# A change to a kernel

A Trainium2 kernel in Tile for eight cores. Each change is traced through the code before it is run; then its result is given, and at the end why.

## The inputs

From the reference program:

~~~python
D_MODEL = 1024
BATCH = 1
SEQ = 1024
DEPTH = 2
GRID_W = 64
CTX_LEN = 256
N_HEADS = 8
N_KV_HEADS = 2
HEAD_DIM = 64
GROUP = N_HEADS // N_KV_HEADS
ATTN_W = N_HEADS * HEAD_DIM
KV_W = N_KV_HEADS * HEAD_DIM
SHORT_W = 512
SHORT_K = 3
CONF_W = 512
CONF_K = 31
N_BRANCH = 3
Q_BLOCK = 128
ROPE_THETA = 10000.0
RMS_EPS = 1e-6
LN_EPS = 1e-5
SPLIT_SIZES = (ATTN_W, KV_W, KV_W, ATTN_W,
               SHORT_W, SHORT_W, SHORT_W, SHORT_W,
               CONF_W, CONF_W, CONF_W,
               N_BRANCH * D_MODEL)
D_IN = sum(SPLIT_SIZES)
K_LO = ATTN_W
V_HI = ATTN_W + 2 * KV_W
kernel_name = "hybrid_gqa_shortconv_conformer_dit_block"
_drawn_inputs = setup_float32
def setup_float32(seed: int = 0) -> dict:
    key = jax.random.key(0)
    ks = jax.random.split(key, 24)
    f32 = jnp.float32
    beta = (8.0 * DEPTH) ** -0.25
    def nrm(k, shape, scale):
        return jax.random.normal(k, shape, f32) * scale
    return {
        "x": nrm(ks[0], (BATCH, SEQ, D_MODEL), 1.0),
        "c": nrm(ks[1], (BATCH, D_MODEL), 1.0),
        "ctx": nrm(ks[2], (BATCH, CTX_LEN, D_MODEL), 1.0),
        "c_ctx": nrm(ks[3], (D_MODEL,), 1.0),
        "w_mod": nrm(ks[4], (DEPTH, D_MODEL, 3 * D_MODEL), D_MODEL ** -0.5),
        "b_mod": nrm(ks[5], (DEPTH, 3 * D_MODEL), 0.02),
        "w_in": nrm(ks[6], (DEPTH, D_MODEL, D_IN), D_MODEL ** -0.5),
        "q_gain": 1.0 + nrm(ks[7], (DEPTH, HEAD_DIM), 0.02),
        "k_gain": 1.0 + nrm(ks[8], (DEPTH, HEAD_DIM), 0.02),
        "w_proj_attn": nrm(ks[9], (DEPTH, ATTN_W, D_MODEL), beta * ATTN_W ** -0.5),
        "w_short_conv": nrm(ks[10], (DEPTH, SHORT_K, SHORT_W), SHORT_K ** -0.5),
        "w_proj_short": nrm(ks[11], (DEPTH, SHORT_W, D_MODEL), beta * SHORT_W ** -0.5),
        "w_conf_dw": nrm(ks[12], (DEPTH, CONF_K, CONF_W), CONF_K ** -0.5),
        "b_conf_dw": nrm(ks[13], (DEPTH, CONF_W), 0.02),
        "conf_ln_g": 1.0 + nrm(ks[14], (DEPTH, CONF_W), 0.02),
        "conf_ln_b": nrm(ks[15], (DEPTH, CONF_W), 0.02),
        "w_proj_conf": nrm(ks[16], (DEPTH, CONF_W, D_MODEL), beta * CONF_W ** -0.5),
        "b_proj_conf": nrm(ks[17], (DEPTH, D_MODEL), 0.02),
        "w_out": nrm(ks[18], (DEPTH, D_MODEL, D_MODEL), beta * D_MODEL ** -0.5),
        "post_ln_g": 1.0 + nrm(ks[19], (DEPTH, D_MODEL), 0.02),
        "post_ln_b": nrm(ks[20], (DEPTH, D_MODEL), 0.02),
    }
def setup_float32(seed=0):
    import zlib
    import numpy as np
    out = dict(_drawn_inputs(seed))
    spreads = {}
    factors = {'ctx': 8.0,
     'c_ctx': 6.027,
     'b_mod': 6.147,
     'q_gain': 8.0,
     'k_gain': 8.0,
     'b_conf_dw': 8.0,
     'conf_ln_g': 58.661,
     'conf_ln_b': 53.441,
     'b_proj_conf': 35.364}
    for name, (base, spread) in spreads.items():
        noise = np.random.default_rng([zlib.crc32(name.encode()), seed]).standard_normal(out[name].shape)
        drawn = base * np.exp(spread * noise) if base else spread * noise
        out[name] = __import__('jax').numpy.asarray(drawn.astype(out[name].dtype))
    for name, factor in factors.items():
        out[name] = (out[name] * factor).astype(out[name].dtype)
    return out
def setup_inputs():
    return {k: jnp.asarray(v).astype(jnp.bfloat16) for k, v in setup_float32(0).items()}
~~~

## The kernel

This version passes the check below. Parts that the changes do not touch are left out, as marked.

~~~python
import numpy as np
import ml_dtypes
import concourse.bass as bass
from concourse import mybir
from concourse.replica_groups import get_dma_mask_from_physical, logical_to_physical_core_id
from concourse.libnrt import PhysicalAddress
BF = mybir.dt.bfloat16
F32 = mybir.dt.float32
I32 = mybir.dt.int32
AF = mybir.ActivationFunctionType
OP = mybir.AluOpType
AX = mybir.AxisListType
GROUPS = [list(range(8))]
ALPHA = (2.0 * 2) ** 0.25
O_Q, O_KV, O_ZA, O_SB, O_SC, O_SH, O_ZS, O_CA, O_CG, O_ZC, O_G = (
    0, 512, 768, 1280, 1792, 2304, 2816, 3328, 3840, 4352, 4864)
KA, KVV, KC, KVC, KL, KW = 0, 256, 386, 450, 482, 546
def input_shard_spec():
    r = ("core_a", "core_b", "hbm")
    return {
        "x": (None, r, None),
        "ctx": (None, r, None),
        "w_mod": (None, None, r),
        "b_mod": (None, r),
    }
C_ID, C_PERM, C_1, C_MK, C_BLK, C_M32, C_N = 0, 128, 256, 259, 263, 265, 297
def _consts():
    p = np.arange(128)
# ... lines 29 to 31 left out
    for i in range(3):
        c[:, C_1 + i] = 1.0 / (512 << i)
    for i in range(4):
        c[i, C_MK + i] = -1.0
        c[64 + i, C_MK + i] = -1.0
    c[p, C_BLK + p // 64] = 0.5 / 64
    c[p, C_M32 + p % 32] = 1.0
    return c.astype(ml_dtypes.bfloat16)
def _rope():
    n = np.arange(1024)
    fr = 10000.0 ** (-np.arange(16) / 16.0)
    tab = np.zeros((8, 128, 256), np.float32)
    for f in range(128):
        d = f % 64
        pos = (n // 64) if d < 32 else (n % 64)
        ang = pos * fr[d % 16]
        sgn = -1.0 if (d % 32) < 16 else 1.0
        tab[:, f, 0:128] = np.cos(ang).reshape(8, 128)
        tab[:, f, 128:256] = (sgn * np.sin(ang)).reshape(8, 128)
    return tab
def kernel(tc, ins, outs):
    nc = tc.nc
    V, S, G, PE = nc.vector, nc.scalar, nc.gpsimd, nc.tensor
# ... lines 55 to 61 left out
    with st:
        P1 = st.enter_context(tc.sbuf_pool(name="persist", bufs=1))
        W2 = st.enter_context(tc.sbuf_pool(name="work2", bufs=2))
        WP = st.enter_context(tc.sbuf_pool(name="weights", bufs=1))
        PP = st.enter_context(tc.psum_pool(name="pproj", bufs=3))
        PS = st.enter_context(tc.psum_pool(name="patt", bufs=3))
        PO = st.enter_context(tc.psum_pool(name="pacc", bufs=2))
        RING = 12 * 8192
        ring = [0, 0]
        def wtile(shape):
            n = 2 * int(np.prod(shape[1:]))
            off = ring[1] if ring[1] + n <= RING else 0
            ring[0] += 1
            ring[1] = off + n
            i = ring[0]
            return WP.tile(shape, BF, name=f"w{i}", tag=f"w{i}", offset=off)
        chain = []
        mods = []
        def wdma(out_, in_, depth=3):
            h = out_.shape[1] // 2
            for a in (0, h):
                d = nc.sync.dma_start(out=out_[:, a:a + h], in_=in_[:, a:a + h])
                if len(chain) == 5:
                    tc.add_manual_dep(d.ins, mods[0].ins.name, mybir.DependencyInfo(mybir.DependencyClass.Sync, mybir.DependencyReason.DATA), reason="modulation first")
                if len(chain) >= depth:
                    tc.add_manual_dep(d.ins, chain[-depth].ins.name, mybir.DependencyInfo(mybir.DependencyClass.Sync, mybir.DependencyReason.DATA), reason="queue depth")
                chain.append(d)
        def pproj(dt=F32, n=512):
            return PP.tile([128, n], dt, name="pp", tag="pp")
        st.enter_context(tc.manual_schedule(engines={mybir.EngineType.PE}))
        c_rows = P1.tile([16, 128], BF, name="c_rows")
        b_rows = P1.tile([6, 128], BF, name="b_rows")
        nc.sync.dma_start(out=c_rows[0:8, :], in_=ins["c"][0].rearrange("(k p) -> k p", p=128))
        cst = P1.tile([128, C_N], BF, name="cst")
# ... lines 96 to 98 left out
        x_nat = P1.tile([128, 1024], BF, name="x_nat", tag="tA")
        ctx_nat = P1.tile([32, 1024], BF, name="ctx_nat", tag="tB")
# ... lines 101 to 106 left out
        prm = P1.tile([100, 128], BF, name="prm")
        row = 0
        R = {}
# ... lines 110 to 113 left out
        rope = P1.tile([128, 256], F32, name="rope")
        dwr = []
        for l in range(2):
            t = P1.tile([128, 128], BF, name=f"dwr{l}")
            V.memset(t[:], 0.0)
            dwr.append(t)
        def load_params_a():
            nc.sync.dma_start(out=rope[:], in_=rope_d[bass.ds(pid_s, 1)].squeeze(0))
        def load_params_b():
            row = 4
            for nm, n in (("w_short_conv", 24), ("b_conf_dw", 8), ("conf_ln_g", 8), ("conf_ln_b", 8),
                          ("b_proj_conf", 16), ("post_ln_g", 16), ("post_ln_b", 16)):
                src = ins[nm]
                src = src.rearrange("l k (c p) -> (l k c) p", p=128) if nm == "w_short_conv" else \
                    src.rearrange("l (c p) -> (l c) p", p=128)
                G.dma_start(out=prm[row:row + n, :], in_=src)
                R[nm] = row
                row += n
        def load_dwr(l):
            w = ins["w_conf_dw"][l]
            for j in range(4):
                nm_ = 8 if j < 3 else 7
                nc.sync.dma_start(out=dwr[l][0:16 * nm_, 32 * j:32 * j + 32],
                                  in_=w[bass.ds(j, nm_, 4), :].rearrange("m (a i) -> m a i", i=32))
        def wchunk_cols(l, col, n):
            t = wtile([128, 8, n])
            wdma(t[:, :, 0:n], ins["w_in"][l].rearrange("(k p) n -> p k n", p=128)[:, :, col:col + n])
            return t
        pc = pproj(BF, 1024)
        pw0 = PS.tile([128, 512], F32, name="pw", tag="ps")
        def heat0(n):
            for _ in range(n):
                PE.matmul(pw0[:, 0:256], ident, cst[:, 0:256], start=True, stop=True, skip_group_check=True)
        heat0(5)
        PE.transpose(pc[:, 0:16], c_rows[0:16, :], ident[0:16, 0:16])
        cth = P1.tile([128, 16], F32, name="cth")
        S.activation(cth[:], pc[:, 0:16], AF.Tanh, scale=0.5)
        csi0 = P1.tile([128, 16], F32, name="csi0")
        V.scalar_tensor_tensor(csi0[:], cth[:], 1.0, pc[:, 0:16], OP.add, OP.mult)
        csk = P1.tile([128, 8, 4], BF, name="csk")
# ... lines 154 to 157 left out
        bmT = P1.tile([128, 6], F32, name="bmT")
        modc = [P1.tile([128, 24, 2], F32, name=f"modc{l}") for l in range(2)]
        def mod_layer(l, wm):
# ... lines 161 to 169 left out
            snd = P1.tile([128, 3, 2], F32, name=f"mod_tx{l}")
# ... lines 171 to 173 left out
            with tc.collective(replica_groups=GROUPS, shared_outs=[dst], sems=1, stream="mod") as cc:
                (rs,) = cc.sems
                inc = cc.remote_dma_broadcast_einops(dst, snd[:].rearrange("p c v -> p (c v)"), remote_sem=rs, repeat="R p c -> S p R c")
                cc.wait_inc(rs, inc, acquire=[dst])
        def mod_cols(l):
            V.tensor_scalar(modc[l][:, 8:16, :], modc[l][:, 8:16, :], 1.0, None, OP.add)
            V.tensor_scalar(modc[l][:, 16:24, :], modc[l][:, 16:24, :], 0.5, None, OP.mult)
# ... lines 181 to 183 left out
        xT = P1.tile([128, 8, 160], BF, name="xT", tag="xT")
        axT = P1.tile([128, 8, 160], BF, name="axT")
# ... lines 186 to 198 left out
        prT = P1.tile([128, 100], F32, name="prT")
        shT = P1.tile([128, 24], BF, name="shT")
        hcb = P1.tile([128, 8], F32, name="hcb")
        hcg = P1.tile([128, 8], F32, name="hcg")
        def params_a():
            pd = pproj(BF, 1024)
            PE.transpose(pd[:, 0:4], prm[0:4, :], ident[0:4, 0:4])
            V.tensor_copy(prT[:, 0:4], pd[:, 0:4])
        def params_b():
            pd = pproj(BF, 1024)
            PE.transpose(pd[:, 0:100], prm[:], ident[0:100, 0:100])
            V.tensor_copy(prT[:, 4:100], pd[:, 4:100])
            a = R["w_short_conv"]
            V.tensor_scalar(shT[:], pd[:, a:a + 24], 0.5, None, OP.mult)
            V.tensor_scalar(hcb[:], prT[:, R["conf_ln_b"]:R["conf_ln_b"] + 8], 0.5, None, OP.mult)
            V.tensor_scalar(hcg[:], prT[:, R["conf_ln_g"]:R["conf_ln_g"] + 8], 0.5, None, OP.mult)
        params_a()
        mkf = P1.tile([128, 4], F32, name="mkf")
        V.tensor_copy(mkf[:], cst[:, C_MK:C_MK + 4])
        permf = P1.tile([128, 128], F32, name="permf")
        V.tensor_copy(permf[:], perm)
        qa = [P1.tile([128, 4, 160], BF, name=f"qa{g}") for g in range(2)]
        kvs = P1.tile([128, KW], BF, name="kvs")
        kvrx = P1.tile([128, 8, KW], BF, name="kvrx")
        vc = P1.tile([128, 2, 130], BF, name="vc")
# ... lines 224 to 232 left out
        hrx = P1.tile([128, 10, 256], BF, name="hrx")
        V.memset(hrx[:, 0, :], 0.0)
        V.memset(hrx[:, 9, :], 0.0)
        hs = P1.tile([128, 4, 64], BF, name="hs")
        V.memset(hs[:], 0.0)
        hp = P1.tile([128, 4, 224], BF, name="hp")
        V.memset(hp[:], 0.0)
        sp = P1.tile([128, 4, 164], BF, name="sp")
        load_params_b()
        def pcol(nm, l, i=0, n=None):
            nn = {"b_proj_conf": 8, "post_ln_g": 8, "post_ln_b": 8, "q_gain": 1, "k_gain": 1}.get(nm, 4)
            c0 = R[nm] + l * nn + i
            return prT[:, c0:c0 + (n or 1)]
        u = P1.tile([128, 8, 160], BF, name="u")
        ulo = P1.tile([128, 8, 32], BF, name="ulo")
        ah1 = P1.tile([128, 8, 128], BF, name="ah1")
        def warm(n, rhs, lhsT=None):
            pw = PS.tile([128, 512], F32, name="pw", tag="ps")
            w = int(np.prod(rhs.shape[1:]))
            o = pw[:, 0:w] if len(rhs.shape) == 2 else pw[:, 0:w].rearrange("p (a b) -> p a b", a=rhs.shape[1])
            for _ in range(n):
                PE.matmul(o, ident if lhsT is None else lhsT, rhs, start=True, stop=True, skip_group_check=True)
        def rsqrt(h, n, dsts, between=lambda: None):
            y = W2.tile([128, n], F32, name="nw_y", tag=f"nwy{n}")
            t = W2.tile([128, n], F32, name="nw_t", tag=f"nwt{n}")
            V.tensor_scalar(y[:].bitcast(I32), h.bitcast(I32), -0.5, float(0x5F3759DF - (1 << 22)), OP.mult, OP.add)
            between()
            for it in range(2):
                if n <= 2:
                    for c in range(n):
                        V.scalar_tensor_tensor(t[:, c:c + 1], y[:, c:c + 1], y[:, c:c + 1], h[:, c:c + 1], OP.mult, OP.mult)
                else:
                    V.tensor_tensor(t[:], y[:], y[:], OP.mult)
                    V.tensor_tensor(t[:], t[:], h, OP.mult)
                between()
                if it == 0:
                    V.scalar_tensor_tensor(y[:], t[:], 1.5, y[:], OP.subtract, OP.mult)
                else:
                    for d_ in dsts:
                        V.scalar_tensor_tensor(d_, t[:], 1.5, y[:], OP.subtract, OP.mult)
        def ln_cols(zt, zq, nk, ones, cx, heat=None):
            n = 2 if cx else 1
            nt = 160 if cx else 128
            pst = pproj()
            if heat:
                warm(heat[0], zq[:, 2:4, :])
            for a, src, on in ((0, zt, ones[0]), (n, zq, ones[1])):
                for c in range(n):
                    for k in range(nk):
                        PE.matmul(pst[:, a + c:a + c + 1], src[:, k, 32 * c:32 * c + 128], on, start=(k == 0), stop=(k == nk - 1))
            if heat:
                warm(heat[1], zq[:, 6:8, :])
            mn = W2.tile([128, n], F32, name="lnm", tag=f"lnm{n}")
            V.tensor_copy(mn[:], pst[:, 0:n])
            x = W2.tile([128, n], F32, name="lnx", tag=f"lnx{n}")
            V.scalar_tensor_tensor(x[:], mn[:], 0.5, mn[:], OP.mult, OP.mult)
            V.scalar_tensor_tensor(x[:], pst[:, n:2 * n], 0.5e-5, x[:], OP.add, OP.subtract)
            yb = W2.tile([128, 2, n], BF, name="lnyb", tag=f"lnyb{n}")
            rsqrt(x[:], n, [yb[:, 0, :]])
            V.tensor_tensor(yb[:, 1, :], mn[:], yb[:, 0, :], OP.mult)
            if heat:
                ab = ln_bcast(yb, n, nt)
                warm(heat[2], zq[:, 4:6, :], yb[:, 0, 0:1].to_broadcast([128, 128]))
                return lambda: ab
            return lambda: ln_bcast(yb, n, nt)
        def ln_bcast(yb, n, nt):
            pb = pproj()
            for i in range(2):
                for c in range(n):
                    PE.matmul(pb[:, nt * i + 128 * c:nt * i + 128 * c + (32 if c else 128)], yb[:, i, c:c + 1].to_broadcast([128, 128]),
                              ident[:, 96:128] if c else ident, start=True, stop=True)
            ab = W2.tile([128, 2, 160], BF, name="lnab", tag="lnab")
            S.activation(ab[:, :, 0:nt], pb[:, 0:2 * nt].rearrange("p (i n) -> p i n", n=nt), AF.Copy)
            return ab
        def make_D(l):
            pd = pproj(BF, 1024)
            PE.transpose(pd[:, 0:128], dwr[l][:], ident)
            wd = P1.tile([128, 128], BF, name="wd", tag="wd")
            V.tensor_scalar(wd[:], pd[:, 0:128], 0.5, None, OP.mult)
            D = P1.tile([128, 128, 32], BF, name="D", tag="D")
            mk = cst[:, C_M32:C_M32 + 32].unsqueeze(1)
            for i in range(4):
                G.tensor_tensor(D[:, 32 * i:32 * i + 32, :], wd[:, 32 * i:32 * i + 32].unsqueeze(2).to_broadcast([128, 32, 32]),
                                mk.to_broadcast([128, 32, 32]), OP.mult)
            return D
        def make_sg(l):
            sg = P1.tile([128, 12, 128], BF, name="sg", tag="sg")
            src = shT[:, 12 * l:12 * l + 12]
            G.affine_select(out=sg[:], in_=src.unsqueeze(2).to_broadcast([128, 12, 128]),
                            pattern=[[0, 12], [-1, 128]], compare_op=OP.is_equal, fill=0.0, base=0, channel_multiplier=1)
            return sg
        heat0(8)
        mod_cols(0)
        uc32 = P1.tile([128, 8, 32], F32, name="uc32")
# ... lines 327 to 336 left out
        def layer(l):
# ... lines 338 to 345 left out
            def mm(ps, w, n):
                for k in range(8):
                    PE.matmul(ps, w(k), u[:, k, 0:n], start=(k == 0), stop=(k == 7))
            def proj(w, cols, n):
                ps = pproj()
                v = ps[:, 0:len(cols) * n].rearrange("p (c n) -> p c n", n=n)
                for i, c in enumerate(cols):
                    mm(v[:, i, :], (lambda k: w[:, k, 128 * c:128 * c + 128]), n)
                return v
            def norm_stat(pv, n, cx):
                nn = 160 if cx else 128
                sq = W2.tile([128, 4, 160], BF, name="sq", tag="sq", bufs=1)
                S.activation(sq[:, 0:n, 0:nn], pv, AF.Square)
                nc_ = 4 * n if cx else 2 * n
                pss = PO.tile([128, 512], F32, name="pss", tag="po")
                for j in range(n):
                    PE.matmul(pss[:, 2 * j:2 * j + 2], sq[:, j, 0:128], blk2, start=True, stop=True)
                    if cx:
                        PE.matmul(pss[:, 2 * n + 2 * j:2 * n + 2 * j + 2], sq[:, j, 32:160], blk2, start=True, stop=True)
                x = W2.tile([128, 16], F32, name="ssx", tag="ssxc")
                V.tensor_scalar(x[:, 0:nc_], pss[:, 0:nc_], 0.5e-6, None, OP.add)
                y = W2.tile([128, 16], F32, name="ssy", tag="ssy")
                yhl = W2.tile([128, 2, 16], BF, name="yhl", tag="yhl")
                rsqrt(x[:, 0:nc_], nc_, [yhl[:, 0, 0:nc_], y[:, 0:nc_]])
                V.tensor_tensor(yhl[:, 1, 0:nc_], y[:, 0:nc_], yhl[:, 0, 0:nc_], OP.subtract)
                return yhl
            def norm_rope(pv, n, j0, ntot, yhl, cx, gain, sink):
                nn = 160 if cx else 128
                py = PO.tile([128, 512], F32, name="py", tag="po")
                yv = py[:, 0:n * nn].rearrange("p (c n) -> p c n", n=nn)
                for i in range(n):
                    for hl in range(2):
                        for c in range(2 if cx else 1):
                            for g in range(2):
                                col = 2 * ntot * c + 2 * (j0 + i) + g
                                PE.matmul(yv[64 * g:64 * g + 64, i, 128 * c:128 * c + (32 if c else 128)], yhl[:, hl, col:col + 1].to_broadcast([128, 64]),
                                          ident[:, 96:128] if c else ident, start=(hl == 0 and c == 0), stop=(hl == 1), skip_group_check=True)
                qdt = F32 if l == 0 else BF
                qn = W2.tile([128, n, nn], qdt, name="qn", tag="qn")
                V.scalar_tensor_tensor(qn[:], pv, gain, yv, OP.mult, OP.mult)
                return lambda: rope_stage(qn, n, ntot, sink)
            def rope_stage(qn, n, ntot, sink):
                pr = PO.tile([128, 512], F32, name="pr", tag="po")
                prv = pr[:, 0:n * 128].rearrange("p (c n) -> p c n", n=128)
                PE.matmul(prv, permf[:] if l == 0 else perm, qn[:, :, 0:128], start=True, stop=True)
                t1 = W2.tile([128, n, 128], F32, name="rt1", tag="rt", bufs=3)
                cosb = rope[:, 0:128].unsqueeze(1).to_broadcast([128, n, 128])
                sinb = rope[:, 128:256].unsqueeze(1).to_broadcast([128, n, 128])
                (V if ntot == 1 else G).tensor_tensor(t1[:], qn[:, :, 0:128], cosb, OP.mult)
                t2 = W2.tile([128, n, 128], F32, name="rt2", tag="rt", bufs=3)
                V.tensor_tensor(t2[:], prv, sinb, OP.mult)
                sink(t1, t2, qn)
# ... lines 398 to 414 left out
            def ksink(t1, t2, qn):
                V.tensor_tensor(kvs[0:64, 0:128], t1[0:64, 0, :], t2[0:64, 0, :], OP.add)
                V.tensor_tensor(kvs[64:128, 128:256], t1[64:128, 0, :], t2[64:128, 0, :], OP.add)
                for g in range(2):
                    b = slice(64 * g, 64 * g + 64)
                    V.tensor_copy(kvs[b, KC + 32 * g:KC + 32 * g + 32], qn[b, 0, 128:160])
                    if l == 0:
                        V.tensor_tensor(kvs[b, KL + 32 * g:KL + 32 * g + 32], qn[b, 0, 128:160], kvs[b, KC + 32 * g:KC + 32 * g + 32], OP.subtract)
            qraw = P1.tile([128, 4, 160], F32, name="qraw")
            def q_proj(h):
                ps = pproj()
                v = ps[:, 0:2 * nt].rearrange("p (c n) -> p c n", n=nt)
                for i in range(2):
                    j = 2 * h + i
                    for k in range(8):
                        for g in range(2):
                            PE.matmul(v[64 * g:64 * g + 64, i, :], w_q[:, k, 256 * g + 64 * j:256 * g + 64 * j + 64], u[:, k, 0:nt], start=(k == 0), stop=(k == 7))
                qe = S.activation(qraw[:, 2 * h:2 * h + 2, 0:nt], v, AF.Copy)
            def qsink(j0):
                def f(t1, t2, qn):
                    jj = slice(j0, j0 + 2)
                    V.tensor_tensor(qa[0][0:64, jj, 0:128], t1[0:64], t2[0:64], OP.add)
                    G.tensor_tensor(qa[1][64:128, jj, 0:128], t1[64:128], t2[64:128], OP.add)
                    if l == 0:
                        V.tensor_copy(qa[0][0:64, jj, 128:160], qn[0:64, :, 128:160])
                        G.tensor_copy(qa[1][64:128, jj, 128:160], qn[64:128, :, 128:160])
                return f
            kraw = P1.tile([128, 1, 160], F32, name="kraw")
# ... lines 443 to 451 left out
            def conf_g(h):
                pg = proj(w_cg, [2 * h, 2 * h + 1], nt)
                tg = W2.tile([128, 2, 160], BF, name="tg", tag="ev", bufs=3)
                te = S.activation(tg[:, :, 0:nt], pg, AF.Tanh, scale=0.5)
                tgs[h] = tg
                if l == 0 and h == 1:
                    ax = S.activation(axT[:], xT[:], AF.Copy, scale=ALPHA)
                    tc.add_manual_dep(ax.ins, te.ins.name, mybir.DependencyInfo(mybir.DependencyClass.Sync, mybir.DependencyReason.DATA), reason="not needed yet")
            def conf_a(h):
                tg = tgs[h]
                pa = proj(w_ca, [2 * h, 2 * h + 1], nt)
                V.scalar_tensor_tensor(hp[:, 2 * h:2 * h + 2, 15:143], tg[:, :, 0:128], 1.0, pa[:, :, 0:128], OP.add, OP.mult)
                if l == 0:
                    V.scalar_tensor_tensor(hp[:, 2 * h:2 * h + 2, 173:205], tg[:, :, 128:160], 1.0, pa[:, :, 128:160], OP.add, OP.mult)
# ... lines 466 to 486 left out
            W = {}
            def short_a(h):
                if h == 0:
                    W["sc"] = wchunk_cols(l, O_SC, 512)
                pg = proj(W["sc"], [2 * h, 2 * h + 1], nt)
                tg = W2.tile([128, 2, 160], BF, name="tg2", tag="tg2")
                S.activation(tg[:, :, 0:nt], pg, AF.Copy)
                W["tg", h] = tg
            def short_b(h):
                if h == 0:
                    W["sh"] = wchunk_cols(l, O_SH, 512)
                pa = proj(W["sh"], [2 * h, 2 * h + 1], nt)
                tg = W["tg", h]
                V.tensor_tensor(sp[:, 2 * h:2 * h + 2, 1:129], tg[:, :, 0:128], pa[:, :, 0:128], OP.mult)
                if l == 0:
                    V.tensor_tensor(sp[:, 2 * h:2 * h + 2, 131:163], tg[:, :, 128:160], pa[:, :, 128:160], OP.mult)
# ... lines 503 to 521 left out
            gt = P1.tile([128, 24, 160], BF, name="gt", tag="gt")
            def gate_unit(q, h):
                if h == 0:
                    W["g", q] = wchunk_cols(l, O_G + 512 * q, 512)
                pg = proj(W["g", q], [2 * h, 2 * h + 1], nt)
                S.activation(gt[:, 4 * q + 2 * h:4 * q + 2 * h + 2, 0:nt], pg, AF.Tanh, scale=0.5)
            def silu_unit(col, name, h):
                if h == 0:
                    W[name] = wchunk_cols(l, col, 512)
                    W[name + "t"] = P1.tile([128, 4, 160], BF, name=name, tag=name)
                t = W[name + "t"]
                pz = proj(W[name], [2 * h, 2 * h + 1], nt)
                th = W2.tile([128, 2, 160], BF, name="th", tag="ev", bufs=3)
                S.activation(th[:, :, 0:nt], pz, AF.Tanh, scale=0.5)
                V.scalar_tensor_tensor(t[:, 2 * h:2 * h + 2, 0:nt], th[:, :, 0:nt], 1.0, pz, OP.add, OP.mult)
            nv = 190 if l == 0 else 128
            hw = nv + 28
            H = [P1.tile([128, 4, 218], BF, name=f"H{q}") for q in range(4)]
            hc2 = P1.tile([128, 4, 160], BF, name="hc2")
            hq = P1.tile([128, 4, 160], BF, name="hq")
            def halo_in():
# ... lines 543 to 553 left out
                for q in range(4):
                    for j in range(4):
                        d_, s_ = H[q][32 * j:32 * j + 32, :, 0:hw], hp[32 * q:32 * q + 32, :, j:j + hw]
                        (V if j < 2 else G).tensor_copy(d_, s_)
            def conv_unit(c):
                Dv = W["D"][:].rearrange("p (m c q) i -> p m c q i", m=8, q=4)
                pcv = pproj()
                for m_ in range(8):
                    for q in range(4):
                        PE.matmul(pcv[32 * q:32 * q + 32, 0:nv], Dv[:, m_, c, q, :], H[q][:, c, 4 * m_:4 * m_ + nv], start=(m_ == 0), stop=(m_ == 7), tile_position=(0, 32 * q))
                b_ = pcol("b_conf_dw", l, c)
                V.tensor_scalar(hc2[:, c, 0:128], pcv[:, 0:128], b_, None, OP.add)
                if l == 0:
                    V.tensor_scalar(hc2[:, c, 128:160], pcv[:, 158:190], b_, None, OP.add)
                V.tensor_tensor(hq[:, c, 0:nt], hc2[:, c, 0:nt], hc2[:, c, 0:nt], OP.mult)
            def conf_ln():
                W["cln"] = ln_cols(hc2, hq, 4, (cst[:, C_1:C_1 + 1], cst[:, C_1 + 1:C_1 + 2]), cxq)
            def conf_ln2():
                ab = W["cln"]()
                hn = hc2
                V.tensor_tensor(hn[:, :, 0:nt], hc2[:, :, 0:nt], ab[:, 0:1, 0:nt].to_broadcast([128, 4, nt]), OP.mult)
                V.tensor_tensor(hn[:, :, 0:nt], hn[:, :, 0:nt], ab[:, 1:2, 0:nt].to_broadcast([128, 4, nt]), OP.subtract)
                s1 = P1.tile([128, 4, 160], BF, name="s1", tag="s1")
                for c in range(4):
                    th = W2.tile([128, 160], BF, name="thc", tag="thc")
                    S.activation(th[:, 0:nt], hn[:, c, 0:nt], AF.Tanh, scale=hcg[:, 4 * l + c:4 * l + c + 1], bias=hcb[:, 4 * l + c:4 * l + c + 1])
                    yy = W2.tile([128, 160], BF, name="yyc", tag="yyc")
                    V.tensor_scalar(yy[:, 0:nt], hn[:, c, 0:nt], pcol("conf_ln_g", l, c), pcol("conf_ln_b", l, c), OP.mult, OP.add)
                    V.scalar_tensor_tensor(s1[:, c, 0:nt], th[:, 0:nt], 1.0, yy[:, 0:nt], OP.add, OP.mult)
                W["s1"] = s1
            yb = P1.tile([128, 4, 160], BF, name="yb")
            yc = P1.tile([128, 4, 160], BF, name="yc")
            ya = P1.tile([128, 4, 160], BF, name="ya")
            def yc_unit():
                V.scalar_tensor_tensor(yc[:, :, 0:nt], W["s1"][:, :, 0:nt], 0.25, W["szct"][:, :, 0:nt], OP.mult, OP.mult)
            def sb_unit(h):
                if h == 0:
                    W["sb"] = wchunk_cols(l, O_SB, 512)
                pb = proj(W["sb"], [2 * h, 2 * h + 1], nt)
                ss = W["szst"]
                V.tensor_tensor(ss[:, 2 * h:2 * h + 2, 0:nt], pb, ss[:, 2 * h:2 * h + 2, 0:nt], OP.mult)
            nv2 = 162 if l == 0 else 128
            def short_conv(h):
                ss = W["szst"]
                pcv = pproj()
                pv = pcv[:, 0:2 * nv2].rearrange("p (c n) -> p c n", n=nv2)
                for i in range(2):
                    c = 2 * h + i
                    for k in range(3):
                        PE.matmul(pv[:, i, :], W["sg"][:, 4 * k + c, :], sp[:, c, k:k + nv2], start=(k == 0), stop=(k == 2))
                V.tensor_tensor(yb[:, 2 * h:2 * h + 2, 0:128], pv[:, :, 0:128], ss[:, 2 * h:2 * h + 2, 0:128], OP.mult)
                if l == 0:
                    V.tensor_tensor(yb[:, 2 * h:2 * h + 2, 128:160], pv[:, :, 130:162], ss[:, 2 * h:2 * h + 2, 128:160], OP.mult)
            wos = []
            def load_wo():
                for h in range(2):
                    wo = wtile([128, 8, 512])
                    wdma(wo[:], ins["w_out"][l].rearrange("(k p) n -> p k n", p=128)[:, :, 512 * h:512 * h + 512])
                    wos.append(wo)
            def gate_wo():
                gr = P1.tile([128, 2, 512], BF, name="gr", tag="tA")
                gbf = P1.tile([128, 8], BF, name="gbf")
                V.tensor_copy(gbf[:].unsqueeze(2), modc[1][:, 16:24, 0:1])
                for h in range(2):
                    pg = pproj()
                    for i in range(4):
                        PE.matmul(pg[:, 128 * i:128 * i + 128], gbf[:, 4 * h + i:4 * h + i + 1].to_broadcast([128, 128]), ident, start=True, stop=True)
                    S.activation(gr[:, h, :], pg[:], AF.Copy)
                W["gr"] = gr
            def gate_wo_piece(i):
                h, k = i // 4, 2 * (i % 4)
                w_ = wos[h][:, k:k + 2, :]
                V.tensor_tensor(w_, w_, W["gr"][:, h, :].unsqueeze(1).to_broadcast([128, 2, 512]), OP.mult)
            def mod_next():
                wm1 = wtile([128, 8, 384])
                wdma(wm1[:, :, 0:384], ins["w_mod"][1].rearrange("(k p) n -> p k n", p=128))
                mod_layer(1, wm1)
                load_dwr(1)
            def U(f, *a):
                return lambda: f(*a)
            def seq(*fs):
                def run():
                    for f in fs:
                        f()
                return run
# ... lines 639 to 651 left out
            def fl(n=1):
                for _ in range(n):
                    if fill:
                        fill.pop(0)()
            def ctx_v():
                vcc = W2.tile([128, 8, 32], BF, name="vcc", tag="vcc", bufs=1)
                V.tensor_copy(vcc[:], kvrx[:, :, KVC:KVC + 32])
                pt_ = pproj(BF, 1024)
                for i in range(2):
                    PE.transpose(pt_[:, 128 * i:128 * i + 128], vcc[:, 4 * i:4 * i + 4, :].rearrange("p a b -> p (a b)"), ident)
                for t in range(2):
                    S.activation(vc[:, t, :].rearrange("p (g d) -> p g d", g=2)[:, :, 0:64], pt_[:, 128 * t:128 * t + 128].rearrange("p (g d) -> p g d", g=2), AF.Copy)
            fl(4 if last else 2)
            mx = W2.tile([128, 8, 3], F32, name="mx", tag="mx")
            for j in range(4):
                for q in range(2):
                    for g in range(2):
                        lo = 64 * g
                        ps = PS.tile([128, 512], F32, name="ps", tag="ps")
# ... lines 671 to 676 left out
            for jp in range(2):
                for g in range(2):
                    lo = 64 * g
                    ps = PS.tile([128, 512], F32, name="ps", tag="ps")
# ... lines 681 to 685 left out
            m = W2.tile([128, 8], BF, name="m", tag="m")
            V.tensor_reduce(m[:], mx[:], AX.X, OP.max)
            if l == 0:
                mc = W2.tile([32, 8], BF, name="mc", tag="mc")
                for jp in range(2):
                    for g in range(2):
                        lo = 64 * g
                        ps = PS.tile([128, 512], F32, name="ps", tag="ps")
# ... lines 694 to 699 left out
            for g in range(2):
                a0 = 64 - 64 * g
                pm = PS.tile([128, 512], F32, name="ps", tag="ps")[a0:a0 + 4, 0:160]
# ... lines 703 to 712 left out
            pog = [PO.tile([128, 512], F32, name="po", tag="po") for g in range(2)]
            steps = [(r, g) for r in range(10) for g in range(2)]
            pts = {}
            def score(r, g):
                ps = PS.tile([128, 512], F32, name="ps", tag="ps")
# ... lines 718 to 725 left out
                pt = W2.tile([128, 512], BF, name="pt", tag="pt", bufs=4)
                S.activation(pt[:], ps[:], AF.Exp, scale=0.125)
                pts[r, g] = pt
            def pvmm(r, g):
                pt = pts.pop((r, g))
                rhs = kvrx[:, r, KVV + 65 * g:KVV + 65 * g + 65] if r < 8 else vc[:, r - 8, 65 * g:65 * g + 65]
                for j in range(4):
                    PE.matmul(pog[g][:, 65 * j:65 * j + 65], pt[:, 128 * j:128 * j + 128], rhs, start=(r == 0 and j == 0), stop=(r == 9), skip_group_check=True)
# ... lines 734 to 739 left out
            if l == 0:
                ptc = []
                for t in range(2):
                    ps = PS.tile([128, 512], F32, name="ps", tag="ps")
# ... lines 744 to 748 left out
                    pt = W2.tile([128, 512], BF, name="pt", tag="pt", bufs=4)
# ... lines 750 to 755 left out
            oN = P1.tile([128, 8, 64], BF, name="oN")
            for g in range(2):
                pv = pog[g][:, 0:260].rearrange("p (j d) -> p j d", d=65)
                rec = W2.tile([128, 4], F32, name="rec", tag="rec")
                V.reciprocal(rec[:].unsqueeze(2), pv[:, :, 64:65])
                V.tensor_tensor(oN[:, 4 * g:4 * g + 4, :], pv[:, :, 0:64], rec[:].unsqueeze(2).to_broadcast([128, 4, 64]), OP.mult)
            if l == 0:
                oNc = P1.tile([32, 8, 64], BF, name="oNc")
                for g in range(2):
                    poc = PS.tile([128, 512], F32, name="ps", tag="ps")
# ... lines 766 to 769 left out
                    rec = W2.tile([128, 4], F32, name="rec", tag="rec")
# ... lines 771 to 781 left out
            mg = P1.tile([128, 8, 160], BF, name="mg")
            def br(b, w, yv, d0):
# ... lines 784 to 788 left out
                mt = W2.tile([128, 2, 160], BF, name="mt", tag="mt", bufs=5)
                g_ = gt[:, 8 * b + d0:8 * b + d0 + 2, 0:nt]
                if b == 2:
                    cb = W2.tile([128, 2, 160], BF, name="cb", tag="ev", bufs=3)
# ... lines 793 to 799 left out
            pT = PO.tile([128, 1024], BF, name="pT", tag="po")
# ... lines 801 to 803 left out
            if l == 0:
                pT2 = PO.tile([128, 1024], BF, name="pT2", tag="po")
# ... lines 806 to 817 left out
            if not last:
                mod_cols(1)
                AB = P1.tile([128, 4, 8], F32, name="AB")
# ... lines 821 to 824 left out
                agb = P1.tile([128, 2, 8], F32, name="agb")
                V.tensor_scalar(agb[:, 0, :], pcol("post_ln_g", 0, 0, 8), ALPHA, None, OP.mult)
                V.tensor_scalar(agb[:, 1, :], pcol("post_ln_b", 0, 0, 8), ALPHA, None, OP.mult)
                z = P1.tile([128, 8, 160], BF, name="z")
                zq = P1.tile([128, 8, 160], BF, name="zq", tag="xT")
                def wo_one(d):
                    v = pproj()[:, 0:nt]
                    for k in range(8):
                        PE.matmul(v, wos[d // 4][:, k, 128 * (d % 4):128 * (d % 4) + 128], mg[:, k, 0:nt], start=(k == 0), stop=(k == 7))
                    return v
                def wo_mm(d0, ks, v=None):
                    if v is None:
                        v = pproj()[:, 0:2 * nt].rearrange("p (c n) -> p c n", n=nt)
                    for i in range(2):
                        d = d0 + i
                        for k in ks:
                            PE.matmul(v[:, i, :], wos[d // 4][:, k, 128 * (d % 4):128 * (d % 4) + 128], mg[:, k, 0:nt], start=(k == 0 and i == 0), stop=(k == 7), skip_group_check=True)
                    return v
                for d0 in range(0, 8, 2):
                    if d0 == 0:
                        pow_ = [wo_mm(0, range(6)), wo_mm(2, range(6))]
                        wo_mm(0, range(6, 8), pow_[0])
                        wo_mm(2, range(6, 8), pow_[1])
                    v = pow_[d0 // 2] if d0 < 4 else wo_mm(d0, range(8)) if d0 < 6 else None
                    vs = [v[:, 0, :], v[:, 1, :]] if v is not None else [wo_one(d0), wo_one(d0 + 1)]
                    for i in range(2):
                        d = d0 + i
                        V.scalar_tensor_tensor(z[:, d, 0:128], vs[i][:, 0:128], modc[0][:, 16 + d, 0:1], axT[:, d, 0:128], OP.mult, OP.add)
                        V.scalar_tensor_tensor(z[:, d, 128:160], vs[i][:, 128:160], modc[0][:, 16 + d, 1:2], axT[:, d, 128:160], OP.mult, OP.add)
                        if d0 == 6:
                            S.activation(zq[:, d, :], z[:, d, :], AF.Square)
                    if d0 < 6:
                        S.activation(zq[:, d0:d0 + 2, :], z[:, d0:d0 + 2, :], AF.Square)
                pst = pproj()
                def stat(src, col, on, ks):
                    for c in range(2):
                        for k in ks:
                            PE.matmul(pst[:, col + c:col + c + 1], src[:, k, 32 * c:32 * c + 128], on, start=(k == 0 and col + c == 0), stop=(k == 7), skip_group_check=True)
                o1, o2 = cst[:, C_1 + 1:C_1 + 2], cst[:, C_1 + 2:C_1 + 3]
                stat(z, 0, o1, range(6))
                stat(zq, 2, o2, range(6))
                stat(z, 0, o1, range(6, 8))
                mb = W2.tile([128, 2], BF, name="lnmb", tag="lnmb", bufs=1)
                S.activation(mb[:], pst[:, 0:2], AF.Copy)
                stat(zq, 2, o2, range(6, 8))
                pbm, pbr = pproj(), pproj()
                def bcast(pb, src):
                    for c in range(2):
                        PE.matmul(pb[:, 128 * c:128 * c + (32 if c else 128)], src[:, c:c + 1].to_broadcast([128, 128]), ident[:, 96:128] if c else ident, start=True, stop=True)
                bcast(pbm, mb)
                warm(11, zq[:, 6:8, :])
                mn = W2.tile([128, 2], F32, name="lnm", tag="lnm2")
                V.tensor_copy(mn[:], pst[:, 0:2])
                x = W2.tile([128, 2], F32, name="lnx", tag="lnx2")
                V.scalar_tensor_tensor(x[:], mn[:], 0.5, mn[:], OP.mult, OP.mult)
                V.scalar_tensor_tensor(x[:], pst[:, 2:4], 0.5e-5, x[:], OP.add, OP.subtract)
                ab = W2.tile([128, 2, 160], BF, name="lnab", tag="lnab")
                S.activation(ab[:, 1, :], pbm[:, 0:160], AF.Copy)
                zn = z
                cx_, lt = slice(128, 160), slice(0, 128)
                G.tensor_tensor(z[:, :, cx_], z[:, :, cx_], ab[:, 1:2, cx_].to_broadcast([128, 8, 32]), OP.subtract)
                subs = list(range(8))
                def sub():
                    if subs:
                        k = subs.pop(0)
                        V.tensor_tensor(z[:, k, lt], z[:, k, lt], ab[:, 1, lt], OP.subtract)
                yb = W2.tile([128, 2], BF, name="lnyb", tag="lnyb2")
                rsqrt(x[:], 2, [yb[:]], between=sub)
                while subs:
                    sub()
                bcast(pbr, yb)
                S.activation(ab[:, 0, :], pbr[:, 0:160], AF.Copy)
                warm(9, zq[:, 4:6, :], yb[:, 0:1].to_broadcast([128, 128]))
                G.tensor_tensor(z[:, :, cx_], z[:, :, cx_], ab[:, 0:1, cx_].to_broadcast([128, 8, 32]), OP.mult)
                for op_, a_ in ((OP.mult, AB[:, 2, :]), (OP.add, AB[:, 3, :])):
                    dst = u if op_ == OP.add else z
                    G.tensor_tensor(dst[:, :, cx_], z[:, :, cx_], a_.unsqueeze(2).to_broadcast([128, 8, 32]), op_)
                for k in range(0, 8, 2):
                    V.tensor_tensor(zn[:, k:k + 2, lt], z[:, k:k + 2, lt], ab[:, 0:1, lt].to_broadcast([128, 2, 128]), OP.mult)
                for d in range(8):
                    if d in (0, 1, 3, 5):
                        S.activation(u[:, d, lt], zn[:, d, lt], AF.Identity, scale=AB[:, 0, d:d + 1], bias=AB[:, 1, d:d + 1])
                    else:
                        V.tensor_scalar(u[:, d, lt], zn[:, d, lt], AB[:, 0, d:d + 1], AB[:, 1, d:d + 1], OP.mult, OP.add)
                pend.append((zn, agb))
            else:
                gb = P1.tile([128, 2, 1024], BF, name="gb", tag="D")
                S.dma_start(out=gb[:, 0, :], in_=ins["post_ln_g"][1:2, :].to_broadcast([128, 1024]))
                S.dma_start(out=gb[:, 1, :], in_=ins["post_ln_b"][1:2, :].to_broadcast([128, 1024]))
                bst = P1.tile([128, 3, 6], F32, name="bst")
                pos = {}
                for n_, (a, b) in enumerate(((0, 512), (512, 896), (896, 1024))):
                    po = (PO if n_ < 2 else PS).tile([128, 512], F32, name="po", tag="po" if n_ < 2 else "ps")
# ... lines 918 to 927 left out
                COLS = ((0, 256), (256, 640), (640, 1024))
                fo = P1.tile([128, 1024], BF, name="fo", tag="tB")
                fr = WP.tile([128, 7 * 1024], BF, name="fr", tag="fr", offset=ring[1] if ring[1] + 14336 <= RING else 0)
                ftb = P1.tile([128, 1024], F32, name="ftb", tag="gt")
                with tc.manual_schedule(engines={mybir.EngineType.DVE, mybir.EngineType.PE}):
                    mv = P1.tile([128, 2], F32, name="mv")
                    V.bn_aggr(mv[:], bst[:].rearrange("p a b -> p (a b)"))
                    x = P1.tile([128, 1], F32, name="fx")
                    V.tensor_scalar(x[:], mv[:, 1:2], 0.5, 0.5e-5, OP.mult, OP.add)
                    def norm_mul(a, b):
                        V.scalar_tensor_tensor(ftb[:, a:b], pos[a, b] if (a, b) in pos else pos[a], mv[:, 0:1], gb[:, 0, a:b], OP.subtract, OP.mult)
                    y = P1.tile([128, 1], F32, name="fy")
                    pieces = [(0, 128), (128, 256), (256, 384)]
                    rsqrt(x[:], 1, [y[:]], between=lambda: norm_mul(*pieces.pop(0)) if pieces else None)
                    def norm_add(a, b):
                        V.scalar_tensor_tensor(fo[:, a:b], ftb[:, a:b], y[:], gb[:, 1, a:b], OP.mult, OP.add)
                    norm_add(0, 256)
                    norm_mul(384, 512)
                    norm_mul(512, 640)
                    norm_add(256, 640)
                    norm_mul(640, 896)
                    norm_mul(896, 1024)
                    norm_add(640, 1024)
                G.memset(fr[:].bitcast(F32), 0.0)
# ... lines 952 to 954 left out
                        def phys(r):
                            return logical_to_physical_core_id(arm.logical - me + r, arm.node_id_4, trn_type="TRN2")
# ... lines 957 to 975 left out
~~~

## The check

Each version is built for the chip and then run in the instruction-level simulator with its race detector on. The run must end, and the outputs must be finite and agree with the reference within bounds. A version can fail by a data race, a semaphore race, a deadlock, NaN or inf, wrong values, a read of memory that it has not written, or a refusal by the build. The simulator fills memory that was never written with NaN and refuses most reads of bytes that still belong to an earlier tile. Tile gives a tile its slot at its first write; tiles of one tag take their slots in the order in which the code first writes them, while other ready work may be reordered; a deadlock over slots is found when the kernel is built.

## Change 1, to the kernel above

~~~diff
--- before.py
+++ after.py
@@ -34,7 +34,7 @@
     for i in range(4):
         c[i, C_MK + i] = -1.0
         c[64 + i, C_MK + i] = -1.0
-    c[p, C_BLK + p // 64] = 0.5 / 64
+    c[p, C_BLK + p // 64] = 1.0 / 64
     c[p, C_M32 + p % 32] = 1.0
     return c.astype(ml_dtypes.bfloat16)
 def _rope():
@@ -252,24 +252,10 @@
             o = pw[:, 0:w] if len(rhs.shape) == 2 else pw[:, 0:w].rearrange("p (a b) -> p a b", a=rhs.shape[1])
             for _ in range(n):
                 PE.matmul(o, ident if lhsT is None else lhsT, rhs, start=True, stop=True, skip_group_check=True)
-        def rsqrt(h, n, dsts, between=lambda: None):
-            y = W2.tile([128, n], F32, name="nw_y", tag=f"nwy{n}")
-            t = W2.tile([128, n], F32, name="nw_t", tag=f"nwt{n}")
-            V.tensor_scalar(y[:].bitcast(I32), h.bitcast(I32), -0.5, float(0x5F3759DF - (1 << 22)), OP.mult, OP.add)
-            between()
-            for it in range(2):
-                if n <= 2:
-                    for c in range(n):
-                        V.scalar_tensor_tensor(t[:, c:c + 1], y[:, c:c + 1], y[:, c:c + 1], h[:, c:c + 1], OP.mult, OP.mult)
-                else:
-                    V.tensor_tensor(t[:], y[:], y[:], OP.mult)
-                    V.tensor_tensor(t[:], t[:], h, OP.mult)
-                between()
-                if it == 0:
-                    V.scalar_tensor_tensor(y[:], t[:], 1.5, y[:], OP.subtract, OP.mult)
-                else:
-                    for d_ in dsts:
-                        V.scalar_tensor_tensor(d_, t[:], 1.5, y[:], OP.subtract, OP.mult)
+        mhalf = P1.tile([128, 16], F32, name="mhalf")
+        V.memset(mhalf[:], -0.5)
+        def rsqrt(dst, x, n):
+            G.tensor_tensor(dst, x, mhalf[:, 0:n], OP.pow)
         def ln_cols(zt, zq, nk, ones, cx, heat=None):
             n = 2 if cx else 1
             nt = 160 if cx else 128
@@ -285,10 +271,10 @@
             mn = W2.tile([128, n], F32, name="lnm", tag=f"lnm{n}")
             V.tensor_copy(mn[:], pst[:, 0:n])
             x = W2.tile([128, n], F32, name="lnx", tag=f"lnx{n}")
-            V.scalar_tensor_tensor(x[:], mn[:], 0.5, mn[:], OP.mult, OP.mult)
-            V.scalar_tensor_tensor(x[:], pst[:, n:2 * n], 0.5e-5, x[:], OP.add, OP.subtract)
+            V.tensor_tensor(x[:], mn[:], mn[:], OP.mult)
+            V.scalar_tensor_tensor(x[:], pst[:, n:2 * n], 1e-5, x[:], OP.add, OP.subtract)
             yb = W2.tile([128, 2, n], BF, name="lnyb", tag=f"lnyb{n}")
-            rsqrt(x[:], n, [yb[:, 0, :]])
+            rsqrt(yb[:, 0, :], x[:], n)
             V.tensor_tensor(yb[:, 1, :], mn[:], yb[:, 0, :], OP.mult)
             if heat:
                 ab = ln_bcast(yb, n, nt)
@@ -363,10 +349,11 @@
                     if cx:
                         PE.matmul(pss[:, 2 * n + 2 * j:2 * n + 2 * j + 2], sq[:, j, 32:160], blk2, start=True, stop=True)
                 x = W2.tile([128, 16], F32, name="ssx", tag="ssxc")
-                V.tensor_scalar(x[:, 0:nc_], pss[:, 0:nc_], 0.5e-6, None, OP.add)
+                V.tensor_scalar(x[:, 0:nc_], pss[:, 0:nc_], 1e-6, None, OP.add)
                 y = W2.tile([128, 16], F32, name="ssy", tag="ssy")
                 yhl = W2.tile([128, 2, 16], BF, name="yhl", tag="yhl")
-                rsqrt(x[:, 0:nc_], nc_, [yhl[:, 0, 0:nc_], y[:, 0:nc_]])
+                rsqrt(y[:, 0:nc_], x[:, 0:nc_], nc_)
+                V.tensor_copy(yhl[:, 0, 0:nc_], y[:, 0:nc_])
                 V.tensor_tensor(yhl[:, 1, 0:nc_], y[:, 0:nc_], yhl[:, 0, 0:nc_], OP.subtract)
                 return yhl
             def norm_rope(pv, n, j0, ntot, yhl, cx, gain, sink):
@@ -567,7 +554,7 @@
                     V.tensor_scalar(hc2[:, c, 128:160], pcv[:, 158:190], b_, None, OP.add)
                 V.tensor_tensor(hq[:, c, 0:nt], hc2[:, c, 0:nt], hc2[:, c, 0:nt], OP.mult)
             def conf_ln():
-                W["cln"] = ln_cols(hc2, hq, 4, (cst[:, C_1:C_1 + 1], cst[:, C_1 + 1:C_1 + 2]), cxq)
+                W["cln"] = ln_cols(hc2, hq, 4, (cst[:, C_1:C_1 + 1], cst[:, C_1:C_1 + 1]), cxq)
             def conf_ln2():
                 ab = W["cln"]()
                 hn = hc2
@@ -860,38 +847,33 @@
                     for c in range(2):
                         for k in ks:
                             PE.matmul(pst[:, col + c:col + c + 1], src[:, k, 32 * c:32 * c + 128], on, start=(k == 0 and col + c == 0), stop=(k == 7), skip_group_check=True)
-                o1, o2 = cst[:, C_1 + 1:C_1 + 2], cst[:, C_1 + 2:C_1 + 3]
+                o1 = cst[:, C_1 + 1:C_1 + 2]
                 stat(z, 0, o1, range(6))
-                stat(zq, 2, o2, range(6))
+                stat(zq, 2, o1, range(6))
                 stat(z, 0, o1, range(6, 8))
                 mb = W2.tile([128, 2], BF, name="lnmb", tag="lnmb", bufs=1)
                 S.activation(mb[:], pst[:, 0:2], AF.Copy)
-                stat(zq, 2, o2, range(6, 8))
+                stat(zq, 2, o1, range(6, 8))
                 pbm, pbr = pproj(), pproj()
                 def bcast(pb, src):
                     for c in range(2):
                         PE.matmul(pb[:, 128 * c:128 * c + (32 if c else 128)], src[:, c:c + 1].to_broadcast([128, 128]), ident[:, 96:128] if c else ident, start=True, stop=True)
                 bcast(pbm, mb)
-                warm(11, zq[:, 6:8, :])
+                warm(5, zq[:, 6:8, :])
                 mn = W2.tile([128, 2], F32, name="lnm", tag="lnm2")
                 V.tensor_copy(mn[:], pst[:, 0:2])
                 x = W2.tile([128, 2], F32, name="lnx", tag="lnx2")
-                V.scalar_tensor_tensor(x[:], mn[:], 0.5, mn[:], OP.mult, OP.mult)
-                V.scalar_tensor_tensor(x[:], pst[:, 2:4], 0.5e-5, x[:], OP.add, OP.subtract)
+                V.tensor_tensor(x[:], mn[:], mn[:], OP.mult)
+                V.scalar_tensor_tensor(x[:], pst[:, 2:4], 1e-5, x[:], OP.add, OP.subtract)
+                yb = W2.tile([128, 2], BF, name="lnyb", tag="lnyb2")
+                rsqrt(yb[:], x[:], 2)
                 ab = W2.tile([128, 2, 160], BF, name="lnab", tag="lnab")
                 S.activation(ab[:, 1, :], pbm[:, 0:160], AF.Copy)
                 zn = z
                 cx_, lt = slice(128, 160), slice(0, 128)
                 G.tensor_tensor(z[:, :, cx_], z[:, :, cx_], ab[:, 1:2, cx_].to_broadcast([128, 8, 32]), OP.subtract)
-                subs = list(range(8))
-                def sub():
-                    if subs:
-                        k = subs.pop(0)
-                        V.tensor_tensor(z[:, k, lt], z[:, k, lt], ab[:, 1, lt], OP.subtract)
-                yb = W2.tile([128, 2], BF, name="lnyb", tag="lnyb2")
-                rsqrt(x[:], 2, [yb[:]], between=sub)
-                while subs:
-                    sub()
+                for k in range(0, 8, 2):
+                    V.tensor_tensor(z[:, k:k + 2, lt], z[:, k:k + 2, lt], ab[:, 1:2, lt].to_broadcast([128, 2, 128]), OP.subtract)
                 bcast(pbr, yb)
                 S.activation(ab[:, 0, :], pbr[:, 0:160], AF.Copy)
                 warm(9, zq[:, 4:6, :], yb[:, 0:1].to_broadcast([128, 128]))
@@ -933,12 +915,13 @@
                     mv = P1.tile([128, 2], F32, name="mv")
                     V.bn_aggr(mv[:], bst[:].rearrange("p a b -> p (a b)"))
                     x = P1.tile([128, 1], F32, name="fx")
-                    V.tensor_scalar(x[:], mv[:, 1:2], 0.5, 0.5e-5, OP.mult, OP.add)
+                    V.tensor_scalar(x[:], mv[:, 1:2], 1e-5, None, OP.add)
                     def norm_mul(a, b):
                         V.scalar_tensor_tensor(ftb[:, a:b], pos[a, b] if (a, b) in pos else pos[a], mv[:, 0:1], gb[:, 0, a:b], OP.subtract, OP.mult)
                     y = P1.tile([128, 1], F32, name="fy")
-                    pieces = [(0, 128), (128, 256), (256, 384)]
-                    rsqrt(x[:], 1, [y[:]], between=lambda: norm_mul(*pieces.pop(0)) if pieces else None)
+                    rsqrt(y[:], x[:], 1)
+                    for a in (0, 128, 256):
+                        norm_mul(a, a + 128)
                     def norm_add(a, b):
                         V.scalar_tensor_tensor(fo[:, a:b], ftb[:, a:b], y[:], gb[:, 1, a:b], OP.mult, OP.add)
                     norm_add(0, 256)
~~~

### Trace

1. The hunks in order.
 - `_consts`: `c[p, C_BLK + p // 64]` goes from 0.5/64 to 1.0/64, in columns 263 and 264 of `cst`.
 - `rsqrt`: the integer-seed Newton routine on V goes, with its tags `nwy{n}` and `nwt{n}`. New are the P1 tile `mhalf` [128,16] F32 holding -0.5 and one `G.tensor_tensor(dst, x, mhalf[:, 0:n], OP.pow)`.
 - `ln_cols`: x becomes the full variance plus 1e-5; `yb[:, 0, :]` is now written by G.
 - `norm_stat`: eps goes to 1e-6; y is written by G, and `yhl[:, 0]` by a V copy.
 - `conf_ln`: the second ones column moves from `C_1 + 1` to `C_1`.
 - Layer-0 post-norm: o2 goes, `warm(11` becomes `warm(5`, the yb tile and rsqrt move up, and eight subtractions of one chunk become four of two.
 - Last-layer norm: full eps, rsqrt on G, and three `norm_mul` calls in a plain loop.

2. What did the old routine compute? Its argument h was x/2. Halving subtracts 2^23 from the float's bits, so -0.5 times those bits adds 2^22, and the constant `0x5F3759DF - (1 << 22)` takes that off again. Each iteration forms t = y·y·h and then (t - 1.5)·y. One pass flips the sign and the second restores it, so the result was +1/sqrt(2h) = x^-0.5. The new operation gives x^-0.5 from the undivided x, so every caller must now supply twice its former argument. That is tested caller by caller below.

3. `norm_stat`. The columns that `blk2` is expected to name carry 1/64 per 64-partition group, so `pss` becomes the mean square of a head instead of half of it. The assignment of `blk2` is in left-out lines; `C_BLK` is the only constant of that shape. Adding 1e-6 then gives mean square plus RMS_EPS, twice the old `0.5e-6` form. 1/64 is exact in bf16. The scale and eps move together, so the result keeps its value.

4. `ln_cols` as called by `conf_ln`. `c[:, C_1 + i] = 1.0 / (512 << i)` gives 1/512, 1/1024 and 1/2048. CONF_W is 512. Before, the mean used 1/512 and the squares 1/1024 (half), with `0.5` on the squared mean. Now both use 1/512: `V.tensor_tensor(x[:], mn[:], mn[:], OP.mult)` gives m², and the next line gives E + 1e-5 - m². That is the variance plus LN_EPS. `conf_ln` is the only printed caller.

5. Layer-0 post-norm. `o1` is column C_1+1, 1/1024, for 1024 features; the old o2 was 1/2048. Both `stat(zq, 2, o1, ...)` calls use the new name, the 0..5 part and the 6..7 part alike, so no half-weighted part remains. x is then E + 1e-5 - m². The accumulation flags in `stat` are unaltered: start only at k=0 with col+c=0, so one clear of the bank for `pst`.

6. Last layer. `mv[:, 1:2]` is the aggregated variance; formerly 0.5·var + 0.5e-5, now var + 1e-5. `V.tensor_scalar(x[:], mv[:, 1:2], 1e-5, None, OP.add)` has the same one-operation form as other lines such as `mod_cols`. This closes the factor for all four callers.

7. Is the new instruction legal in its memories? The inputs x are W2 or P1 SBUF tiles (lnx, ssx, fx) and `mhalf` is P1; destinations lnyb, ssy, fy are SBUF. No PSUM tile reaches G; PSUM is read by V before, into x. The Trainium skill's PSUM page states that GpSimd can never touch PSUM, and that is kept here. The operation itself, `pow` with two tensor inputs on this engine: the Trainium skill does not say. It stays as residual uncertainty. Output bf16 in two calls is an ordinary output cast, not an accumulation.

8. Shapes. `ln_cols`: dst `yb[:, 0, :]` is [128,n], x [128,n], `mhalf[:, 0:n]` [128,n], n = 1 or 2. `norm_stat`: nc_ = 4n with context or 2n without; `sq` has four slots, so n ≤ 4 and nc_ ≤ 16, exactly the width of `mhalf`, ssx, ssy and yhl. Post-norm: `yb[:]` is [128,2] with n=2. Last: [128,1]. All match.

9. Who writes `mhalf`? `V.memset(mhalf[:], -0.5)` covers all 16 columns, directly before `def rsqrt`, before any layer code. G's read is a dependency on V's write through a tracked tile, so a semaphore is generated. The tile name is used nowhere else in the printed code. The growth is 64 bytes of data per partition, and at least eight-odd small scratch slots go away.

10. Can x be negative, so that the power gives NaN? In `norm_stat` x is a sum of squares plus 1e-6. In the last layer the variance comes from `bn_aggr`, plus eps. In the two mean-square cases the squares are rounded to bf16 (`hq`, `zq`), an error of at most about 2^-9 per term, averaged over 512 or 1024 features. A negative needs m² more than several hundred times the variance. `hc2` is a 31-tap convolution with a bias of spread 0.16 across channels, and z sums alpha·x of unit spread with a branch output. Neither has a dominant common mean. The first uses of unrounded token windows at 32·c read columns 32..159 of tiles filled to 160 for l == 0. No NaN path follows.

11. `norm_stat` again: y is written by G over 0:nc_, V copies it to `yhl[:, 0]`, and V takes y - hi into `yhl[:, 1]`. Hi and low parts sum to y as before. The read of hi after the copy on V is a tracked tile dependency; the Vector page warns that a DRAIN alone does not cover this, and Tile emits the wait. In `ln_cols`, V's product with `yb[:, 0, :]` after G's write is a cross-engine edge of the same kind.

12. Slot order in the post-norm. `lnyb2` and `lnab` are separate tags with 2 slots each. yb's first write is now G's power, which needs only x; x needs `pst` complete. `ab` is first written by S from `pbm`. No writer of yb waits on `ab` any more, so the graph loses edges. PE order: `bcast(pbm, mb)`, warm(5), `bcast(pbr, yb)`; the last waits for G, and G waits on V's x, which waits on earlier `stat` matmuls. No cycle. The name yb rebinds the layer's P1 tile here, but the branches that use that tile have been emitted earlier, and the rebinding existed already.

13. The subtraction loop: k = 0, 2, 4, 6 covers chunks 0..7 once; `ab[:, 1:2, lt]` broadcast is [128,2,128], matching z. G's subtraction takes columns 128:160, V's 0:128, so they are disjoint. The multiply by `ab[:, 0:1, lt]` follows on V after all four. warm(5) merely repeats matmuls into a throwaway `pw` bank.

14. Last-layer order under manual DVE order: old `between` ran three times, pieces (0,128), (128,256), (256,384). The new loop emits exactly those, then `norm_add(0, 256)` reads y and waits on G. `norm_mul(384, 512)` and later ones still precede their adds: 256..640 is covered before `norm_add(256, 640)`. G's power needs only V's x, earlier in that order, so no cycle. A lambda and `pieces` are gone with no remaining user.

15. Any leftover user of the old signature, `rsqrt(h, n, dsts)`? All four printed calls are in the new form, `dst, x, n`. Left-out lines cannot be judged here.

16. Weighing: every halved factor is doubled together with its eps and ones column, and the dependency graph only loses interleaving. The riskiest new access is G's read of x and `mhalf` for the power, closed by the tracked memset `V.memset(mhalf[:], -0.5)` and by all operands being in SBUF. What remains open is acceptance of `pow` in this form. The forecast is that the version passes.

Verdict before the run: it passes the check (chance of passing: 87 in 100).

### Result

The version passed the check.

## Why change 1 passed

A near version read memory that it had not written, or went out of bounds:

~~~text
concourse.bass_interp.WorkerFailure: Worker process crashed during simulation: 1 (exit code 1), 2 (exit code 1), 3 (exit code 1), 4 (exit code 1), 5 (exit code 1), 6 (exit code 1), 7 (exit code 1), 8 (exit code 1)
Worker 1 raised RuntimeError: Attempt to read data for sbuf tensor ftb_3720 (id: 319) accessed memory that's potentially conflicting with
- gt_628 (line 512, id: 72)
- gt_2477 (line 512, id: 215)
~~~

From that version to this one (the hunks that bear on the fault; 7 others are left out):

~~~diff
--- before.py
+++ after.py
@@ -255,10 +255,6 @@
         mhalf = P1.tile([128, 16], F32, name="mhalf")
         V.memset(mhalf[:], -0.5)
-        def rsqrt(h, n, dsts, between=lambda: None):
-            t = W2.tile([128, n], F32, name="nw_t", tag=f"nwt{n}")
-            G.tensor_tensor(t[:], h, mhalf[:, 0:n], OP.pow)
-            for d_ in dsts:
-                V.tensor_scalar(d_, t[:], 0.7071067811865476, None, OP.mult)
-                between()
+        def rsqrt(dst, x, n):
+            G.tensor_tensor(dst, x, mhalf[:, 0:n], OP.pow)
         def ln_cols(zt, zq, nk, ones, cx, heat=None):
             n = 2 if cx else 1
@@ -924,10 +916,11 @@
                     V.bn_aggr(mv[:], bst[:].rearrange("p a b -> p (a b)"))
                     x = P1.tile([128, 1], F32, name="fx")
-                    V.tensor_scalar(x[:], mv[:, 1:2], 0.5, 0.5e-5, OP.mult, OP.add)
+                    V.tensor_scalar(x[:], mv[:, 1:2], 1e-5, None, OP.add)
                     def norm_mul(a, b):
                         V.scalar_tensor_tensor(ftb[:, a:b], pos[a, b] if (a, b) in pos else pos[a], mv[:, 0:1], gb[:, 0, a:b], OP.subtract, OP.mult)
                     y = P1.tile([128, 1], F32, name="fy")
-                    pieces = [(0, 128), (128, 256), (256, 384)]
-                    rsqrt(x[:], 1, [y[:]], between=lambda: norm_mul(*pieces.pop(0)) if pieces else None)
+                    rsqrt(y[:], x[:], 1)
+                    for a in (0, 128, 256):
+                        norm_mul(a, a + 128)
                     def norm_add(a, b):
                         V.scalar_tensor_tensor(fo[:, a:b], ftb[:, a:b], y[:], gb[:, 1, a:b], OP.mult, OP.add)
~~~

The weak point was the last layer's `ftb`, allocated with `tag="gt"`, so it takes over the bytes of the `gt` tiles. Every column a `norm_add` reads must first be written by a `norm_mul`.

The new loop `for a in (0, 128, 256): norm_mul(a, a + 128)` fills 0 to 384. The later calls fill 384–512, 512–640, 640–896 and 896–1024. Each of the adds 0–256, 256–640 and 640–1024 therefore finds its columns written.

The near version kept `pieces` with `between=`, but its `rsqrt` called `between()` only inside `for d_ in dsts`. With `[y[:]]` that is one call: only 0–128 was written and 128–384 never. `norm_add(0, 256)` then read 128–256, bytes 512–1023 of the tile in each partition. The message names a read of `ftb_3720` against `gt_628` and `gt_2477`, which fits. It names no instruction, so that read is the likely first one.

In the kernel before the change, Newton called `between()` three times: after the seed and once in each of two iterations. The deciding rule is the stated check that bytes still belonging to an earlier tile may not be read, and the message shows it. The rescaling also holds: each argument, eps and weight is doubled together.

On a chip. No chip run of this version is shown, and a pass in the simulator leaves that open.

The trace in hindsight. Step 14 decided it: it counts the three old calls of `between`, matches them to the new loop and orders every piece before its add.

Step 16's "the dependency graph only loses interleaving" is false. Each root is now V writing x, G's `pow`, then V or PE reading the result, so V-to-G and G-to-reader edges are added, as step 9 itself says for `mhalf`. Step 12's "No writer of yb waits on `ab` any more, so the graph loses edges" errs in the same way: the old Newton lines read only y, t and x, so yb never had a data dependency on `ab`. Step 16 also ranks G's operands as riskiest, while `ftb` coverage was what the near version broke.

Step 3 rested on left-out lines for `blk2`, and step 12 for the emitted branches. Step 9's "eight-odd small scratch slots" and step 10's missing common mean are guesses. The pass settles that the checker accepts `pow` on G and that no NaN arose on these inputs.

To carry over. When a helper that ran a callback between its steps is replaced, count the old and new callback calls and check that every column later read, above all in a tile that reuses another's tag, is still written.
